# A change to a kernel

A Trainium2 kernel in Tile. Each change is traced through the code before it is run; then its result is given, and at the end why.

## The inputs

From the reference program:

~~~python
D_MODEL = 1024
BATCH = 1
SEQ = 2048
DEPTH = 1
MLA_HEADS = 8
Q_LORA_RANK = 384
KV_LORA_RANK = 128
QK_NOPE_DIM = 64
QK_ROPE_DIM = 32
V_HEAD_DIM = 64
QK_HEAD_DIM = QK_NOPE_DIM + QK_ROPE_DIM
MLA_WIDTH = MLA_HEADS * V_HEAD_DIM
Q_BLOCK = 128
ROPE_THETA = 10000.0
SGU_GROUPS = 8
SGU_GROUP_DIM = 64
SGU_WIDTH = SGU_GROUPS * SGU_GROUP_DIM
CHUNK = 128
RMS_EPS = 1e-6
LN_EPS = 1e-5
DN_ALPHA = (2.0 * DEPTH) ** 0.25
DN_BETA = (8.0 * DEPTH) ** -0.25
IN_SPLITS = (Q_LORA_RANK, KV_LORA_RANK, QK_ROPE_DIM, MLA_WIDTH,
             SGU_WIDTH, SGU_WIDTH, SGU_WIDTH, D_MODEL, D_MODEL)
IN_WIDTH = sum(IN_SPLITS)
kernel_name = "hybrid_mla_sgu_gated_deepnorm"
_first_inputs = setup_inputs
_narrow_inputs = setup_inputs
~~~

The reference program's inputs, by name, type and shape:

~~~text
x: float32 [1, 2048, 1024]
positions: int32 [1, 2048]
w_in: float32 [1, 1024, 4640]
b_in: float32 [1, 4640]
g_q: float32 [1, 384]
w_uq: float32 [1, 384, 8, 96]
g_kv: float32 [1, 128]
w_ukv: float32 [1, 128, 8, 128]
w_oa: float32 [1, 512, 1024]
sgu_ln_g: float32 [1, 512]
sgu_ln_b: float32 [1, 512]
w_s: float32 [1, 8, 128, 128]
b_s: float32 [1, 8, 128]
w_ob: float32 [1, 512, 1024]
w_out: float32 [1, 1024, 1024]
ln_g: float32 [1, 1024]
ln_b: float32 [1, 1024]
~~~

## The kernel

This version passes the check below. Parts that the changes do not touch are left out, as marked.

~~~python
from contextlib import ExitStack
import numpy as np
import concourse.bass as bass
import concourse.tile as tile
from concourse import mybir
from concourse._compat import with_exitstack
F32 = mybir.dt.float32
F32R = mybir.dt.float32r
I32 = mybir.dt.int32
AF = mybir.ActivationFunctionType
ALU = mybir.AluOpType
AX = mybir.AxisListType
PSUM = bass.MemoryType.PSUM
DRAM = bass.MemoryType.DRAM
P = 128
S = 2048
D = 1024
KD = D // P
H = 8
QR, KVR = 384, 128
DN, DR, DV = 64, 32, 64
DH = DN + DR
LAT = QR + KVR + DR
W = 512
C = 512
NT = S // P
SCALE = DH ** -0.5
RMS_EPS = 1e-6
LN_EPS = 1e-5
ALPHA = 2.0 ** 0.25
NEG = -1.0e30
INV_FREQ = [float.fromhex(v) for v in (
# ... lines 33 to 36 left out
    '0x1.0624de0000000p-10', '0x1.26d42c0000000p-11', '0x1.4b96be0000000p-12',
    '0x1.74eea60000000p-13')]
MT_ZA, MT_U, MT_ZB, MT_GA, MT_GB, MT = 0, 4, 8, 12, 20, 28
MT_ORDER = [m for f in range(4) for m in (MT_U + f, MT_ZB + f, MT_ZA + f)] + list(range(MT_GA, MT))
LAG_S, LAG_E, LAG_H, LAG_T, LAG_O = 1500.0, 700.0, 1500.0, 2100.0, 1500.0
FILL = 1.19
@with_exitstack
def hybrid_layer_kernel(ctx, tc, xT, x, pos, invf, w_lat, b_lat, w_v, b_v,
                        w_feat, b_feat, g_q, w_uq, g_kv, w_ukv, sg_g, sg_b,
                        wsT, bsT, w_ab, w_out, ln_g, ln_b, out):
    nc = tc.nc
    act, dve, pool, pe, sp = nc.scalar, nc.vector, nc.gpsimd, nc.tensor, nc.sync
    def split(src, hi, lo):
        act.copy(hi, src)
        dve.tensor_tensor(lo, src, hi.bitcast(F32), op=ALU.subtract)
    def mm3(ps, a, b, first, last):
        mm(ps, a[0], b[0], start=first, stop=False)
        mm(ps, a[0], b[1], start=False, stop=False)
        mm(ps, a[1], b[0], start=False, stop=last)
    def rsqrt(dst, ssum, scale, eps, tmp, half):
        dve.tensor_scalar(tmp, ssum, scale, eps, op0=ALU.mult, op1=ALU.add)
        pool.tensor_tensor(dst, tmp, half, op=ALU.pow)
    keep = [False]
    def inorder(ins):
        if keep[0]:
            tc.keep_in_program_order(ins)
    def mm(*args, **kw):
        inorder(pe.matmul(*args, **kw))
    dram = ctx.enter_context(tc.tile_pool(name="dram", bufs=1, space=DRAM))
    qnd = dram.tile([H // 2, 2 * DN, 2, S], F32, name="qnd")
    qrd = dram.tile([H // 4, 4 * DR, 2, S], F32, name="qrd")
    kd = dram.tile([H // 2, 2 * DN, 2, S], F32, name="kd")
    krd = dram.tile([DR, 2, S], F32, name="krd")
    vd = dram.tile([H, P, NT, 2 * DV], F32, name="vd")
    otd = [dram.tile([W, C], F32, name=f"otd{c}") for c in range(4)]
    mxd = [dram.tile([W, C], F32, name=f"mxd{c}") for c in range(4)]
    gd = [dram.tile([MT, P, C], F32, name=f"gd{c}") for c in range(4)]
    rd = dram.tile([H, S], F32, name="rd")
    cp = ctx.enter_context(tc.tile_pool(name="cp", bufs=1))
    ident = cp.tile([P, P], F32, name="ident")
    dve.memset(ident, 0.0)
    pool.affine_select(out=ident, in_=ident, compare_op=ALU.not_equal, fill=1.0,
                       base=0, pattern=[[-1, P]], channel_multiplier=1)
    mask = cp.tile([P, P], F32, name="mask")
    dve.memset(mask, 0.0)
    pool.affine_select(out=mask, in_=mask, compare_op=ALU.is_ge, fill=NEG,
                       base=0, pattern=[[-1, P]], channel_multiplier=1)
    half = cp.tile([P, 2], F32, name="half")
    dve.memset(half, -0.5)
    bft = cp.tile([P, MT], F32, name="bft")
    bfh = cp.tile([P, MT], F32, name="bfh")
    xp_cm = tc.tile_pool(name="xp", bufs=2, side="right")
    xp = xp_cm.__enter__()
    xs_cm = tc.tile_pool(name="xs", bufs=3, side="right")
    xs = xs_cm.__enter__()
    xT_v = xT.rearrange("(k p) s -> p k s", p=P)
    xt = {}
    def x_pieces(c):
        hi = xp.tile([P, KD, C], F32R, tag="xh", name=f"xh{c}")
        lo = xp.tile([P, KD, C], F32R, tag="xl", name=f"xl{c}")
        xt[c] = (hi, lo)
        for k in range(0, KD, 2):
            st = xs.tile([P, 2, C], F32, tag="st", name="xst")
            sp.dma_start(st, xT_v[:, k:k + 2, c * C:(c + 1) * C])
            for j in range(2):
                yield
                split(st[:, j, :], hi[:, k + j, :], lo[:, k + j, :])
    def load_x(c):
        for _ in x_pieces(c):
            pass
    uctx = ExitStack()
    lctx = ExitStack()
    wp = uctx.enter_context(tc.tile_pool(name="p1w", bufs=1, side="right"))
    wk = uctx.enter_context(tc.tile_pool(name="p1k", bufs=2, side="right"))
    ev = uctx.enter_context(tc.tile_pool(name="p1e", bufs=3, side="right"))
    ps_t = uctx.enter_context(tc.tile_pool(name="p1t", bufs=2, space=PSUM, side="right"))
    ps_u = uctx.enter_context(tc.tile_pool(name="p1u", bufs=3, space=PSUM, side="right"))
    wl_ = lctx.enter_context(tc.tile_pool(name="p1x", bufs=1))
    lt = lctx.enter_context(tc.tile_pool(name="p1y", bufs=2))
    ps_l = lctx.enter_context(tc.tile_pool(name="p1l", bufs=3, space=PSUM))
    wlh = wl_.tile([P, KD, LAT], F32R, name="wlh")
    wll = wl_.tile([P, KD, LAT], F32R, name="wll")
    hi0 = xp.tile([P, KD, C], F32R, tag="xh", name="xh0")
    lo0 = xp.tile([P, KD, C], F32R, tag="xl", name="xl0")
    for k in range(0, KD, 2):
        st = (xs.tile([P, 2, C], F32, tag="st", name="xst") if k < 6 else
              ev.tile([P, 2, C], F32, tag="e", name="xst"))
        ws = wk.tile([P, 2, LAT], F32, tag=("lh", "ll")[k // 2 % 2], name="wst")
        for j in ((0, 1), (1, 2)) if k == 0 else ((0, 2),):
            sp.dma_start(st[:, j[0]:j[1]], xT_v[:, k + j[0]:k + j[1], 0:C])
            sp.dma_start(ws[:, j[0]:j[1]], w_lat[:, k + j[0]:k + j[1], :])
        for j in range(2):
            split(st[:, j, :], hi0[:, k + j, :], lo0[:, k + j, :])
            split(ws[:, j, :], wlh[:, k + j, :], wll[:, k + j, :])
    xt[0] = (hi0, lo0)
    blat = wl_.tile([P, LAT], F32, name="blat")
    sp.dma_start(blat, b_lat.partition_broadcast(P))
    load_x(1)
    cc = wp.tile([P, NT, 16], F32, name="cc")
    sn = wp.tile([P, NT, 16], F32, name="sn")
    ns = wp.tile([P, NT, 16], F32, name="ns")
    posi = wp.tile([P, NT], I32, name="posi")
    sp.dma_start(posi, pos)
    fr = wp.tile([P, 16], F32, name="fr")
    sp.dma_start(fr, invf.partition_broadcast(P))
    posf = wp.tile([P, NT], F32, name="posf")
    tc.keep_in_program_order(dve.tensor_copy(posf, posi))
    ra = wk.tile([P, NT, 16], F32, tag="qr", name="ra")
    rb = wk.tile([P, NT, 16], F32, tag="qw", bufs=1, name="rb")
    dve.tensor_tensor(ra, posf.unsqueeze(2).to_broadcast([P, NT, 16]),
                      fr.unsqueeze(1).to_broadcast([P, NT, 16]), op=ALU.mult)
    MAGIC = 12582912.0
    dve.tensor_scalar(rb, ra, float(1.0 / (2.0 * np.pi)), MAGIC, op0=ALU.mult, op1=ALU.add)
    dve.tensor_scalar(rb, rb, -MAGIC, None, op0=ALU.add)
    C1 = 6.28125
    C2 = float(np.uint32(np.float32(2.0 * np.pi - C1).view(np.uint32) & np.uint32(0xFFFFE000)).view(np.float32))
    C3 = float(np.float32(2.0 * np.pi - C1 - C2))
    for cst in (C1, C2, C3):
        dve.scalar_tensor_tensor(ra, rb, -cst, ra, op0=ALU.mult, op1=ALU.add)
    PI = 3.1415925
    dve.tensor_scalar(ra, ra, PI, -PI, op0=ALU.min, op1=ALU.max)
    act.activation(sn, ra, AF.Sin)
    dve.tensor_scalar(rb, ra, -1.0, None, op0=ALU.mult)
    dve.tensor_tensor(rb, rb, ra, op=ALU.min)
    dve.tensor_scalar(rb, rb, float(np.pi / 2), None, op0=ALU.add)
    act.activation(cc, rb, AF.Sin)
    dve.tensor_scalar(ns, sn, -1.0, None, op0=ALU.mult)
    wqh = wp.tile([P, 3, H * DH], F32R, name="wqh")
    wql = wp.tile([P, 3, H * DH], F32R, name="wql")
    wkh = wp.tile([P, 2 * W], F32R, name="wkh")
    wkl = wp.tile([P, 2 * W], F32R, name="wkl")
    gq = wp.tile([P, 3], F32, name="gq")
    gk = wp.tile([P, 1], F32, name="gk")
    sp.dma_start(gq, g_q)
    sp.dma_start(gk, g_kv)
    tc.keep_in_program_order(dve.tensor_scalar(gq, gq, SCALE, None, op0=ALU.mult))
    for t in range(3):
        st = xs.tile([P, 2, C], F32, tag="st", name="uqs")
        v = st.rearrange("p a b -> p (a b)")[:, :H * DH]
        sp.dma_start(v, w_uq[:, t, :])
        act.activation(v, v, AF.Copy, scale=gq[:, t:t + 1])
        split(v, wqh[:, t, :], wql[:, t, :])
    st = xs.tile([P, 2, C], F32, tag="st", name="uks")
    v = st.rearrange("p a b -> p (a b)")
    sp.dma_start(v, w_ukv)
    act.activation(v, v, AF.Copy, scale=gk)
    split(v, wkh, wkl)
    def rope(dst, src, t0, n, heads, nm):
        def tb(tab):
            a = tab[:, t0:t0 + n, :]
            if heads > 1:
                a = a.to_broadcast([P, heads, 16])
            return a
        m = n * heads
        s4 = src.rearrange("p m (a b) -> p m a b", a=2)
        d4 = dst.rearrange("p m (a b) -> p m a b", a=2)
        t = wk.tile([P, m, 2, 16], F32, tag=f"rt{m}", bufs=1, name=nm)
        for a in range(2):
            dve.tensor_tensor(d4[:, :, a, :], s4[:, :, a, :], tb(cc), op=ALU.mult)
            dve.tensor_tensor(t[:, :, a, :], s4[:, :, 1 - a, :], tb(ns if a == 0 else sn), op=ALU.mult)
        dve.tensor_tensor(d4, d4, t, op=ALU.add)
    krs = {}
    def latent(c, ts):
        xh, xl = xt[c]
        pss = {}
        for n, t in enumerate(ts):
            for h2 in range(2):
                pl, tag = ((ps_l, "l"), (ps_t, "pt"), (ps_u, "u"), (ps_l if h2 else ps_u, "ul"[h2]))[n]
                pss[t, h2] = pl.tile([P, C], F32, tag=tag, name="psl")[:, :272]
        order = ([(k, t, h2) for k in range(KD) for t in ts for h2 in range(2)] if len(ts) > 1
                 else [(k, t, h2) for t in ts for h2 in range(2) for k in range(KD)])
        for k, t, h2 in order:
            tk = slice(t * P, (t + 1) * P)
            cs = slice(h2 * 272, (h2 + 1) * 272)
            mm3(pss[t, h2], (xh[:, k, tk], xl[:, k, tk]),
                (wlh[:, k, cs], wll[:, k, cs]), k == 0, k == KD - 1)
        for t in ts:
            lat = lt.tile([P, LAT], F32, tag="lat", name="lat")
            for h2 in range(2):
                cs = slice(h2 * 272, (h2 + 1) * 272)
                dve.tensor_tensor(lat[:, cs], pss[t, h2], blat[:, cs], op=ALU.add)
            cn = lt.tile([P, QR + KVR], F32, tag="cn", name="cn")
            ss = lt.tile([P, 2], F32, tag="ss", name="ss")
            act.activation(cn[:, :QR], lat[:, :QR], AF.Square, scale=float(QR ** -0.5), accum_out=ss[:, 0:1])
            act.activation(cn[:, QR:], lat[:, QR:QR + KVR], AF.Square, scale=float(KVR ** -0.5),
                           accum_out=ss[:, 1:2])
            rs = lt.tile([P, 2], F32, tag="rs", name="rs")
            rsqrt(rs, ss, 1.0, RMS_EPS, ss, half[:, :2])
            dve.tensor_scalar(cn[:, :QR], lat[:, :QR], rs[:, 0:1], None, op0=ALU.mult)
            dve.tensor_scalar(cn[:, QR:], lat[:, QR:QR + KVR], rs[:, 1:2], None, op0=ALU.mult)
            kr = wk.tile([P, 1, DR], F32, tag="kr", bufs=5, name="kr")
            rope(kr, lat[:, QR + KVR:].unsqueeze(1), 4 * c + t, 1, 1, "krt")
            krs[c, t] = kr
            yield t, cn
    def latent_T(t, cn, lh, ll):
        pt = ps_t.tile([P, 4, P], F32, tag="pt", name="pt")
        for f in range(4):
            pe.transpose(pt[:, f, :], cn[:, f * P:(f + 1) * P], ident)
        tk = slice(t * P, (t + 1) * P)
        split(pt, lh[:, :, tk], ll[:, :, tk])
    def evict(ps, rows, dst):
        e = ev.tile([P, 2, C], F32R, tag="e", name="e")
        split(ps, e[:rows, 0, :], e[:rows, 1, :])
        sp.dma_start(dst, e[:rows].bitcast(F32))
    def up(c, lh, ll):
        tok = slice(c * C, (c + 1) * C)
        pk = ps_t.tile([DR, C], F32, tag="pt", name="pk")
# ... lines 244 to 246 left out
        qrs = ev.tile([P, 2, 2, C], F32R, tag="qrs", bufs=1, name="qrs")
        qrt = {}
        def turn_q(t):
            tk = slice(t * P, (t + 1) * P)
            q2 = qrt.pop(t).rearrange("p h d -> p (h d)")
            pr = ps_t.tile([P, 2, P], F32, tag="pt", name="pr")
            for e in range(2):
                pe.transpose(pr[:, e, :], q2[:, e * P:(e + 1) * P], ident)
            split(pr, qrs[:, :, 0, tk], qrs[:, :, 1, tk])
        for t in range(4):
            tk = slice(t * P, (t + 1) * P)
            ps = ps_u.tile([P, C], F32, tag="u", name="psr")
            for f in range(3):
                mm3(ps[:, :256], (lh[:, f, tk], ll[:, f, tk]),
                    (wqh[:, f, W:], wql[:, f, W:]), f == 0, f == 2)
            qw = wk.tile([P, H, DR], F32, tag="qw", bufs=1, name="qw")
            act.copy(qw, ps[:, :256].rearrange("p (h d) -> p h d", h=H))
            qr = wk.tile([P, H, DR], F32, tag="qr", name="qr")
            rope(qr, qw, 4 * c + t, 1, H, "qrt")
            ps = ps_u.tile([P, C], F32, tag="u", name="psk")
            cs = slice(t * P, (t + 1) * P)
            mm3(ps, (wkh[:, cs], wkl[:, cs]), (lh[:, 3, :], ll[:, 3, :]), True, True)
            evict(ps, P, kd[t, :, :, tok])
            ps = ps_u.tile([P, C], F32, tag="u", name="psv")
            mm3(ps, (lh[:, 3, tk], ll[:, 3, tk]), (wkh[:, W:], wkl[:, W:]), True, True)
            e = ev.tile([P, 2, C], F32R, tag="e", name="ve")
            vt = e.rearrange("p a b -> p (a b)").rearrange("p (h i d) -> p h i d", h=H, i=2)
            split(ps.rearrange("p (h d) -> p h d", h=H), vt[:, :, 0, :], vt[:, :, 1, :])
            sp.dma_start(vd[:, :, 4 * c + t, :].rearrange("h p d -> p h d"),
                         vt.rearrange("p h i d -> p h (i d)").bitcast(F32))
# ... lines 277 to 279 left out
            ps = ps_u.tile([P, C], F32, tag="u", name="psq")
            for f in range(3):
                mm3(ps, (wqh[:, f, cs], wql[:, f, cs]), (lh[:, f, :], ll[:, f, :]), f == 0, f == 2)
            evict(ps, P, qnd[t, :, :, tok])
            if t < 3:
                yield
        turn_q(3)
        for e in range(2):
            sp.dma_start(qrd[e, :, :, tok], qrs[:, e].bitcast(F32))
        yield
    pend = iter(())
    for c in range(4):
        if c > 1:
            load_x(c)
        lh = wk.tile([P, 4, C], F32R, tag="lh", name="lh")
        ll = wk.tile([P, 4, C], F32R, tag="ll", name="ll")
        for ts in ([(0, 1, 2, 3)] if c == 0 else [(0,), (1,), (2,), (3,)]):
            for t, cn in latent(c, ts):
                next(pend, None)
                latent_T(t, cn, lh, ll)
        pend = up(c, lh, ll)
    lctx.close()
    with ExitStack() as ph:
        va = ph.enter_context(tc.tile_pool(name="p2v", bufs=1))
        ps_a = ph.enter_context(tc.tile_pool(name="p2a", bufs=2, space=PSUM))
        wvh = va.tile([P, KD, W], F32R, name="wvh")
        wvl = va.tile([P, KD, W], F32R, name="wvl")
        for k in range(0, KD, 2):
            st = xs.tile([P, 2, W], F32, tag="st", name="wvs")
            sp.dma_start(st, w_v[:, k:k + 2, :])
            for j in range(2):
                split(st[:, j, :], wvh[:, k + j, :], wvl[:, k + j, :])
        bv = va.tile([P, W], F32, name="bv")
        sp.dma_start(bv, b_v.partition_broadcast(P))
        def gelu_v(c, t):
            xh, xl = xt[c]
            tk = slice(t * P, (t + 1) * P)
            ps = ps_a.tile([P, W], F32, tag="a", name="psa")
            for k in range(KD):
                mm3(ps, (xh[:, k, tk], xl[:, k, tk]), (wvh[:, k, :], wvl[:, k, :]),
                    k == 0, k == KD - 1)
            gv = va.tile([P, W], F32, tag="gv", bufs=4, name="gv")
            dve.tensor_tensor(gv, ps, bv, op=ALU.add)
            act.activation(gv, gv, AF.Gelu_apprx_tanh)
            bst = va.tile([P, 6], F32, tag="bst", bufs=2, name="bst")
            mv = va.tile([P, 2], F32, tag="mv", bufs=4, name="mv")
            rs = va.tile([P, 1], F32, tag="rs", bufs=4, name="rs")
            tm = va.tile([P, 1], F32, tag="tm", bufs=2, name="tm")
            dve.bn_stats(bst, gv)
            dve.bn_aggr(mv, bst)
            rsqrt(rs, mv[:, 1:2], 1.0, LN_EPS, tm, half[:, :1])
            return gv, mv, rs
        sp.dma_start(bft, b_feat)
        dve.tensor_scalar(bfh, bft, 0.5, None, op0=ALU.mult)
        early = []
        for t in range(4):
            next(pend, None)
            early.append(gelu_v(2, t))
        assert next(pend, None) is None
        uctx.close()
        fw_cm = tc.tile_pool(name="fw", bufs=2, side="right")
        fw = fw_cm.__enter__()
        psg_cm = tc.tile_pool(name="p3G", bufs=2, space=PSUM, side="right")
        ps_g = psg_cm.__enter__()
        wp = ph.enter_context(tc.tile_pool(name="p2w", bufs=1))
        wk = ph.enter_context(tc.tile_pool(name="p2k", bufs=2))
        ps_m = ph.enter_context(tc.tile_pool(name="p2m", bufs=2, space=PSUM))
        ps_t = ph.enter_context(tc.tile_pool(name="p2t", bufs=2, space=PSUM))
        wsh = wp.tile([P, H, P], F32R, name="wsh")
        wsl = wp.tile([P, H, P], F32R, name="wsl")
        sgg = wp.tile([P, W], F32, name="sgg")
        sgb = wp.tile([P, W], F32, name="sgb")
        def mixer():
            st = xs.tile([P, 2, C], F32, tag="st", name="wsst")
            v = st.rearrange("p a (b d) -> p (a b) d", d=P)
            sp.dma_start(v, wsT)
            pool.affine_select(out=v, in_=v, compare_op=ALU.is_ge, fill=0.0, base=0,
                               pattern=[[0, H], [1, P]], channel_multiplier=-1)
            split(v, wsh, wsl)
            sp.dma_start(sgg, sg_g.partition_broadcast(P))
            sp.dma_start(sgb, sg_b.partition_broadcast(P))
            bs = wp.tile([P, H], F32, name="bs")
            sp.dma_start(bs, bsT)
            ones = wp.tile([P, 2], F32R, name="ones")
            dve.tensor_scalar(ones, half, -2.0, None, op0=ALU.mult)
            rsum = wp.tile([P, H, 2], F32, name="rsum")
            pr = ps_t.tile([P, H, 2], F32, tag="t", name="prs")
            for g in range(H):
                mm(pr[:, g, :], wsh[:, g, :], ones, start=True, stop=False)
                mm(pr[:, g, :], wsl[:, g, :], ones, start=False, stop=True)
            act.copy(rsum, pr)
            for g in range(H):
                ds = slice(g * DV, (g + 1) * DV)
                dve.tensor_scalar(sgb[:, ds], sgb[:, ds], rsum[:, g, 0:1], bs[:, g:g + 1],
                                  op0=ALU.mult, op1=ALU.add)
            dve.tensor_scalar(sgg, sgg, 0.25, None, op0=ALU.mult)
            dve.tensor_scalar(sgb, sgb, 0.25, None, op0=ALU.mult)
        def norm(vh, vl, t, gv, mv, rs):
            dve.tensor_scalar(gv, gv, mv[:, 0:1], rs, op0=ALU.subtract, op1=ALU.mult)
            split(gv, vh[:, t, :], vl[:, t, :])
        def mix(c, vh, vl):
            um = wk.tile([P, 4, W], F32, tag="um", bufs=1, name="um")
            for g2 in range(4):
                pm = ps_m.tile([P, 2, 4, 64], F32, tag="m", name="psm")
                for e in range(2):
                    g = 2 * g2 + e
                    ds = slice(g * 64, (g + 1) * 64)
                    mm3(pm[:, e], (wsh[:, g, :], wsl[:, g, :]),
                        (vh[:, :, ds], vl[:, :, ds]), True, True)
                for e in range(2):
                    g = 2 * g2 + e
                    ds = slice(g * 64, (g + 1) * 64)
                    dve.tensor_tensor(um[:, :, ds], pm[:, e],
                                      sgg[:, ds].unsqueeze(1).to_broadcast([P, 4, 64]), op=ALU.mult)
            for t in range(4):
                dve.tensor_tensor(um[:, t, :], um[:, t, :], sgb, op=ALU.add)
            for m in range(4):
                pt = ps_t.tile([P, C], F32, tag="t", name="ptu")
                for t in range(4):
                    pe.transpose(pt[:, t * P:(t + 1) * P], um[:, t, m * P:(m + 1) * P], ident)
                mo = wk.tile([P, C], F32, tag="mo", name="mo")
                act.copy(mo, pt)
                pool.dma_start(mxd[c][m * P:(m + 1) * P, :], mo)
        pend = None
        for c in (2, 3, 0, 1):
            if c == 0:
                load_x(0)
                load_x(1)
            vh = wk.tile([P, 4, W], F32R, tag="vh", name="vh")
            vl = wk.tile([P, 4, W], F32R, tag="vl", name="vl")
            for t in range(4):
                norm(vh, vl, t, *(early[t] if c == 2 else gelu_v(c, t)))
                if c == 3 and t == 1:
                    mixer()
                if pend and t == 2:
                    mix(*pend)
            pend = (c, vh, vl)
        mix(*pend)
    def gates():
        def weights(m):
            st = xs.tile([P, KD, P], F32, tag="st", name="fst")
            sp.dma_start(st, w_feat[m])
            wh = fw.tile([P, KD, P], F32R, tag="fwh", name="fwh")
            wl = fw.tile([P, KD, P], F32R, tag="fwl", name="fwl")
            for k in range(0, KD, 4):
                split(st[:, k:k + 4, :], wh[:, k:k + 4, :], wl[:, k:k + 4, :])
            return wh, wl
        gu, late = {}, []
        def group(m, c, wh, wl):
            xh, xl = xt[c]
            ps = ps_g.tile([P, C], F32, tag="g", name="psg")
            for k in range(KD):
                mm3(ps, (wh[:, k, :], wl[:, k, :]), (xh[:, k, :], xl[:, k, :]),
                    k == 0, k == KD - 1)
                if k < KD - 1:
                    yield
            o = fw.tile([P, C], F32, tag="fo", name="fo")
            if m >= MT_GA:
                act.activation(o, ps, AF.Tanh, scale=0.5, bias=bfh[:, m:m + 1])
                pool.dma_start(gd[c][m], o)
                yield
                return
            dve.tensor_scalar(o, ps, bft[:, m:m + 1], None, op0=ALU.add)
            late.append(finish(m, c, o))
            next(late[-1])
            yield
        def finish(m, c, o):
            t = fw.tile([P, C], F32, tag="ft", name="ft")
            if MT_U <= m < MT_ZB:
                act.activation(t, o, AF.Square)
                yield
                dve.tensor_scalar(t, t, 0.044715, 1.0, op0=ALU.mult, op1=ALU.add)
                dve.tensor_tensor(t, t, o, op=ALU.mult)
                act.activation(t, t, AF.Tanh, scale=float(np.sqrt(2.0 / np.pi)))
                yield
                g = fw.tile([P, C], F32, tag="gu", bufs=3, name="gu")
                dve.scalar_tensor_tensor(g, t, 1.0, o, op0=ALU.add, op1=ALU.mult)
                gu[m - MT_U, c] = g
            else:
                act.activation(t, o, AF.Tanh, scale=0.5)
                yield
                dve.scalar_tensor_tensor(o, t, 1.0, o, op0=ALU.add, op1=ALU.mult)
                if m >= MT_ZB:
                    dve.tensor_tensor(o, o, gu.pop((m - MT_ZB, c)), op=ALU.mult)
                pool.dma_start(gd[c][m], o)
        for cs2 in ((0, 1), (2, 3)):
            ms_ = [[m] for m in MT_ORDER]
            ms_ = (ms_[:-2] + [ms_[-2] + ms_[-1]] if cs2[0] == 0 else
                   [ms_[0] + ms_[1]] + ms_[2:])
            for ms in ms_:
                w = {m: weights(m) for m in ms}
                for c in cs2:
                    pieces = (x_pieces(2) if c == 1 and ms is ms_[-1] else
                              x_pieces(3) if c == 2 and ms is ms_[0] else iter(()))
                    for m in ms:
                        for n, _ in enumerate(group(m, c, *w[m])):
                            if n % 2 == 0:
                                next(pieces, None)
                            yield
                            late[:] = [f for f in late if next(f, f) is not f]
                    for _ in pieces:
                        pass
    fill = gates()
    for _ in range(48):
        next(fill)
    with ExitStack() as ph:
        kp = ph.enter_context(tc.tile_pool(name="p3k", bufs=2))
        pp = ph.enter_context(tc.tile_pool(name="p3p", bufs=4))
        sm = ph.enter_context(tc.tile_pool(name="p3s", bufs=2))
        ps_s = ph.enter_context(tc.tile_pool(name="p3S", bufs=4, space=PSUM))
        ps_t = ph.enter_context(tc.tile_pool(name="p3T", bufs=1, space=PSUM))
        ps_o = ph.enter_context(tc.tile_pool(name="p3O", bufs=1, space=PSUM))
        def head(h):
            Kh = kp.tile([DH, S], F32R, tag="Kh", name="Kh")
            Kl = kp.tile([DH, S], F32R, tag="Kl", name="Kl")
            Vt = kp.tile([P, NT, 2 * DV], F32R, tag="V", name="V")
            for ks in (slice(0, 512), slice(512, S)) if h == 0 else (slice(0, S),):
                for i, K in enumerate((Kh, Kl)):
                    sp.dma_start(K[:DN, ks].bitcast(F32), kd[h // 2, h % 2 * DN:(h % 2 + 1) * DN, i, ks])
                    sp.dma_start(K[DN:, ks].bitcast(F32), krd[:, i, ks])
            sp.dma_start(Vt.bitcast(F32), vd[h])
            return Kh, Kl, Vt
        class Block:
            def __init__(self, h, qc, hds):
                self.h, self.qc = h, qc
                self.nk = 2 * (qc + 1)
                self.Qt = kp.tile([DH, 2, 256], F32R, tag="Q", name="Q")
                qs = slice(qc * 256, (qc + 1) * 256)
                sp.dma_start(self.Qt[:DN].bitcast(F32), qnd[h // 2, h % 2 * DN:(h % 2 + 1) * DN, :, qs])
                sp.dma_start(self.Qt[DN:].bitcast(F32), qrd[h // 4, h % 4 * DR:(h % 4 + 1) * DR, :, qs])
                if h not in hds:
                    hds[h] = head(h)
                self.Kh, self.Kl, self.Vt = hds[h]
                self.todo = []
                for j in range(2):
# ... lines 515 to 517 left out
                    self.todo += [(j, i, k0, k1 - k0, i == nt - 1)
                                  for i, (k0, k1) in enumerate(zip([0] + ends, ends))]
                self.pr, self.sts, self.turned = [], [], []
                self.kt = self.kv = 0
                self.po = None
            def score(self):
                j, i, k0, n, last = self.todo.pop(0)
                Qh, Ql = (self.Qt[:, e, j * P:(j + 1) * P] for e in range(2))
                if i == 0:
                    self.mx = sm.tile([P, 4], F32, tag="mx", name="mx")
                    self.nm = sm.tile([P, 1], F32, tag="nm", name="nm")
                ps = ps_s.tile([P, 512], F32, tag="s", name="pss")
# ... lines 530 to 540 left out
                if last:
                    if i > 0:
                        dve.tensor_reduce(self.nm, self.mx[:, :i + 1], axis=AX.X, op=ALU.max, negate=True)
                    pr = pp.tile([P, S], F32, tag="p", name="pr")
# ... lines 545 to 550 left out
            def turn(self):
                k = self.kt
                pt = ps_t.tile([P, 2, 256], F32, tag="t", name="pt")
                ph_ = pp.tile([P, 2, 256], F32R, tag="ph", bufs=2, name="ph")
                pl_ = pp.tile([P, 2, 256], F32R, tag="pl", bufs=2, name="pl")
# ... lines 556 to 571 left out
            def product(self, lo):
                k, ph_, pl_ = self.turned.pop(0) if lo else self.turned[0]
                if k == 0 and not lo:
                    self.po = ps_o.tile([P, 256], F32, tag="o", name="po")
                po, nk = self.po, self.nk
                for i in range(2):
                    q0 = P if (k == nk - 2 and i == 1) else 0
                    mm(po[:, q0:], self.Vt[:, k + i, :], (pl_ if lo else ph_)[:, i, q0:],
                       start=not lo and k + i == 0, stop=lo and k + i == nk - 1)
                self.kv += 2 * lo
                if self.kv == nk:
                    o1 = sm.tile([DV, 256], F32, tag="o1", name="o1")
                    o2 = sm.tile([DV, 256], F32, tag="o2", name="o2")
                    with tc.high_priority():
                        act.copy(o1, po[DV:, :])
                        dve.tensor_tensor(o2, po[:DV, :], o1, op=ALU.add)
                    pool.dma_start(otd[self.qc // 2][self.h * DV:(self.h + 1) * DV,
                                                     self.qc % 2 * 256:(self.qc % 2 + 1) * 256], o2)
                return 2 * 109.0
        ls = sm.tile([P, H, NT, 4], F32, tag="ls", bufs=1, name="ls")
        dve.memset(ls, 0.0)
        keep[0] = True
# ... lines 594 to 602 left out
        def block(n):
            if n < len(order) and blocks[n] is None:
                h, qc = order[n]
                if n % 8 == 1 and h + 1 < H:
                    hds[h + 1] = head(h + 1)
                blocks[n] = Block(h, qc, hds)
# ... lines 609 to 650 left out
        l1 = sm.tile([P, H * NT], F32, tag="l1", bufs=1, name="l1")
        dve.tensor_reduce(l1, ls.rearrange("p h b i -> p (h b) i"), axis=AX.X, op=ALU.add)
        dve.tensor_scalar(l1, l1, 2.0, None, op0=ALU.mult)
        pl1 = ps_t.tile([P, P], F32, tag="t", name="pl1")
        pe.transpose(pl1, l1, ident)
        r1 = sm.tile([P, P], F32, tag="r1", bufs=1, name="r1")
        dve.reciprocal(r1, pl1)
        sp.dma_start(rd.rearrange("h (b q) -> (h b) q", q=P), r1)
        for _ in fill:
            pass
        keep[0] = False
# ... lines 662 to 665 left out
    with ExitStack() as ph:
        wa = ph.enter_context(tc.tile_pool(name="p4a", bufs=2))
        yp = ph.enter_context(tc.tile_pool(name="p4y", bufs=1))
        mp = ph.enter_context(tc.tile_pool(name="p4m", bufs=1))
        wk = ph.enter_context(tc.tile_pool(name="p4k", bufs=2))
        wp = ph.enter_context(tc.tile_pool(name="p4w", bufs=1))
        ps_a = ph.enter_context(tc.tile_pool(name="p4A", bufs=2, space=PSUM))
        ps_o = ph.enter_context(tc.tile_pool(name="p4o", bufs=3, space=PSUM))
        woh = wp.tile([P, KD, D], F32R, name="woh")
        wol = wp.tile([P, KD, D], F32R, name="wol")
        lng = wp.tile([P, D], F32, name="lng")
        lnb = wp.tile([P, D], F32, name="lnb")
        def load_wout(k):
            st = wa.tile([P, 2, 4, P], F32, tag="wst", name="wost")
            v = st.rearrange("p a b c -> p (a b c)")
            sp.dma_start(v, w_out[:, k, :])
            split(v, woh[:, k, :], wol[:, k, :])
        for c in range(4):
            tok = slice(c * C, (c + 1) * C)
            yah = yp.tile([P, 4, C], F32R, tag="yah", name="yah")
            yal = yp.tile([P, 4, C], F32R, tag="yal", name="yal")
            ybh = yp.tile([P, 4, C], F32R, tag="ybh", name="ybh")
            ybl = yp.tile([P, 4, C], F32R, tag="ybl", name="ybl")
            for f in range(4):
                fs = slice(f * P, (f + 1) * P)
                y = wa.tile([P, C], F32, tag="y", name="y")
                z = wa.tile([P, C], F32, tag="z", name="zb")
# ... lines 693 to 696 left out
            for f in range(4):
                fs = slice(f * P, (f + 1) * P)
                o = wa.tile([P, C], F32, tag="o", name="o")
                z = wa.tile([P, C], F32, tag="z", name="z")
                r = wa.tile([P, C], F32, tag="r", name="r")
# ... lines 702 to 708 left out
            mh = mp.tile([P, KD, C], F32R, tag="mh", name="mh")
            ml = mp.tile([P, KD, C], F32R, tag="ml", name="ml")
            for m in range(8):
                st = wa.tile([P, 2, 4, P], F32, tag="wst", name="wabst")
                sp.dma_start(st, w_ab[m])
                wh = wa.tile([P, 2, 4, P], F32R, tag="wh", name="wabh")
                wl = wa.tile([P, 2, 4, P], F32R, tag="wl", name="wabl")
                split(st, wh, wl)
                ga = wa.tile([P, C], F32, tag="ga", name="ga")
                gb = wa.tile([P, C], F32, tag="gb", name="gb")
                sp.dma_start(ga, gd[c][MT_GA + m])
                sp.dma_start(gb, gd[c][MT_GB + m])
                pb = ps_a.tile([P, C], F32, tag="b", name="pb")
                pa = ps_a.tile([P, C], F32, tag="a", name="pa")
# ... lines 723 to 735 left out
            for t in range(4):
                tk = slice(t * P, (t + 1) * P)
                row = slice(c * C + t * P, c * C + (t + 1) * P)
                xr = wk.tile([P, D], F32, tag="xr", name="xr")
                sp.dma_start(xr, x[row, :])
                bst = wk.tile([P, 2, 6], F32, tag="bst", name="bst")
                for n in range(2):
                    ns_ = slice(n * 512, (n + 1) * 512)
                    po = ps_o.tile([P, 512], F32, tag="o", name="po4")
# ... lines 745 to 749 left out
                mv = wk.tile([P, 2], F32, tag="mv", name="mv")
                rs = wk.tile([P, 1], F32, tag="rs", name="rs")
                tm = wk.tile([P, 1], F32, tag="tm", name="tm")
# ... lines 753 to 794 left out
_INS = ["xT", "x", "pos", "invf", "w_lat", "b_lat", "w_v", "b_v", "w_feat", "b_feat",
        "g_q", "w_uq", "g_kv", "w_ukv", "sg_g", "sg_b", "wsT", "bsT", "w_ab", "w_out", "ln_g", "ln_b"]
def kernel(**inputs):
# ... lines 798 to 802 left out
    for name in _INS:
        a = laid[name]
        arrays[f"in_{name}_dram"] = a
        args.append(nc.dram_tensor(f"in_{name}_dram", a.shape, mybir.dt.from_np(a.dtype), kind="ExternalInput").ap())
    args.append(nc.dram_tensor("out_0_dram", (S, D), F32, kind="ExternalOutput").ap())
# ... lines 808 to 812 left out
~~~

## The check

Each version is built for the chip and then run in the instruction-level simulator with its race detector on. The run must end, and the outputs must be finite and agree with the reference within bounds. A version can fail by a data race, a semaphore race, a deadlock, NaN or inf, wrong values, a read of memory that it has not written, or a refusal by the build. The simulator fills memory that was never written with NaN and refuses most reads of bytes that still belong to an earlier tile. Tile gives a tile its slot at its first write; tiles of one tag take their slots in the order in which the code first writes them, while other ready work may be reordered; a deadlock over slots is found when the kernel is built. The race detector takes semaphore waits and drains, with what follows from them, as order. Queue order serves between TensorE's matmuls and transposes, except in the row-tile case below; on another engine it does not order a compute instruction's write after an earlier compute instruction's read, whatever the distance. It also counts as data races, when nothing orders them, two engines on one PSUM bank and 32-partition quadrant, reads included; two matmuls from different row tiles of one tiling mode into one bank and quadrant; and two Pool instructions in which different Q7 cores both read or both write the same 16 partitions, the cores being counted from each operand's start partition. A wait on an engine's compute instruction covers its earlier compute instructions. Most reads of SBUF or PSUM bytes last written under another tensor's name are refused, padding included.

## Change 1, to the kernel above

~~~diff
--- before.py
+++ after.py
@@ -37,9 +37,9 @@
     '0x1.0624de0000000p-10', '0x1.26d42c0000000p-11', '0x1.4b96be0000000p-12',
     '0x1.74eea60000000p-13')]
 MT_ZA, MT_U, MT_ZB, MT_GA, MT_GB, MT = 0, 4, 8, 12, 20, 28
-MT_ORDER = [m for f in range(4) for m in (MT_U + f, MT_ZB + f, MT_ZA + f)] + list(range(MT_GA, MT))
+MT_ORDER = [m for f in range(4) for m in (MT_U + f, MT_ZB + f, MT_ZA + f)]
 LAG_S, LAG_E, LAG_H, LAG_T, LAG_O = 1500.0, 700.0, 1500.0, 2100.0, 1500.0
-FILL = 1.19
+FILL = 0.46
 @with_exitstack
 def hybrid_layer_kernel(ctx, tc, xT, x, pos, invf, w_lat, b_lat, w_v, b_v,
                         w_feat, b_feat, g_q, w_uq, g_kv, w_ukv, sg_g, sg_b,
@@ -91,16 +91,19 @@
     xs = xs_cm.__enter__()
     xT_v = xT.rearrange("(k p) s -> p k s", p=P)
     xt = {}
-    def x_pieces(c):
-        hi = xp.tile([P, KD, C], F32R, tag="xh", name=f"xh{c}")
-        lo = xp.tile([P, KD, C], F32R, tag="xl", name=f"xl{c}")
-        xt[c] = (hi, lo)
-        for k in range(0, KD, 2):
+    def x_half(c, f):
+        xt.setdefault(c, {})[f] = tuple(xp.tile([P, 4, C], F32R, tag=f"x{f}{e}", name=f"x{f}{e}{c}") for e in range(2))
+    def xk(c, k):
+        return tuple(x[:, k % 4, :] for x in xt[c][k // 4])
+    def x_pieces(c, halves=(0, 1)):
+        for f in halves:
+            x_half(c, f)
+        for k in range(4 * halves[0], 4 * halves[-1] + 4, 2):
             st = xs.tile([P, 2, C], F32, tag="st", name="xst")
             sp.dma_start(st, xT_v[:, k:k + 2, c * C:(c + 1) * C])
             for j in range(2):
                 yield
-                split(st[:, j, :], hi[:, k + j, :], lo[:, k + j, :])
+                split(st[:, j, :], *xk(c, k + j))
     def load_x(c):
         for _ in x_pieces(c):
             pass
@@ -116,8 +119,8 @@
     ps_l = lctx.enter_context(tc.tile_pool(name="p1l", bufs=3, space=PSUM))
     wlh = wl_.tile([P, KD, LAT], F32R, name="wlh")
     wll = wl_.tile([P, KD, LAT], F32R, name="wll")
-    hi0 = xp.tile([P, KD, C], F32R, tag="xh", name="xh0")
-    lo0 = xp.tile([P, KD, C], F32R, tag="xl", name="xl0")
+    x_half(0, 0)
+    x_half(0, 1)
     for k in range(0, KD, 2):
         st = (xs.tile([P, 2, C], F32, tag="st", name="xst") if k < 6 else
               ev.tile([P, 2, C], F32, tag="e", name="xst"))
@@ -126,9 +129,8 @@
             sp.dma_start(st[:, j[0]:j[1]], xT_v[:, k + j[0]:k + j[1], 0:C])
             sp.dma_start(ws[:, j[0]:j[1]], w_lat[:, k + j[0]:k + j[1], :])
         for j in range(2):
-            split(st[:, j, :], hi0[:, k + j, :], lo0[:, k + j, :])
+            split(st[:, j, :], *xk(0, k + j))
             split(ws[:, j, :], wlh[:, k + j, :], wll[:, k + j, :])
-    xt[0] = (hi0, lo0)
     blat = wl_.tile([P, LAT], F32, name="blat")
     sp.dma_start(blat, b_lat.partition_broadcast(P))
     load_x(1)
@@ -197,7 +199,6 @@
         dve.tensor_tensor(d4, d4, t, op=ALU.add)
     krs = {}
     def latent(c, ts):
-        xh, xl = xt[c]
         pss = {}
         for n, t in enumerate(ts):
             for h2 in range(2):
@@ -208,7 +209,7 @@
         for k, t, h2 in order:
             tk = slice(t * P, (t + 1) * P)
             cs = slice(h2 * 272, (h2 + 1) * 272)
-            mm3(pss[t, h2], (xh[:, k, tk], xl[:, k, tk]),
+            mm3(pss[t, h2], tuple(x[:, tk] for x in xk(c, k)),
                 (wlh[:, k, cs], wll[:, k, cs]), k == 0, k == KD - 1)
         for t in ts:
             lat = lt.tile([P, LAT], F32, tag="lat", name="lat")
@@ -312,11 +313,10 @@
         bv = va.tile([P, W], F32, name="bv")
         sp.dma_start(bv, b_v.partition_broadcast(P))
         def gelu_v(c, t):
-            xh, xl = xt[c]
             tk = slice(t * P, (t + 1) * P)
             ps = ps_a.tile([P, W], F32, tag="a", name="psa")
             for k in range(KD):
-                mm3(ps, (xh[:, k, tk], xl[:, k, tk]), (wvh[:, k, :], wvl[:, k, :]),
+                mm3(ps, tuple(x[:, tk] for x in xk(c, k)), (wvh[:, k, :], wvl[:, k, :]),
                     k == 0, k == KD - 1)
             gv = va.tile([P, W], F32, tag="gv", bufs=4, name="gv")
             dve.tensor_tensor(gv, ps, bv, op=ALU.add)
@@ -337,10 +337,6 @@
             early.append(gelu_v(2, t))
         assert next(pend, None) is None
         uctx.close()
-        fw_cm = tc.tile_pool(name="fw", bufs=2, side="right")
-        fw = fw_cm.__enter__()
-        psg_cm = tc.tile_pool(name="p3G", bufs=2, space=PSUM, side="right")
-        ps_g = psg_cm.__enter__()
         wp = ph.enter_context(tc.tile_pool(name="p2w", bufs=1))
         wk = ph.enter_context(tc.tile_pool(name="p2k", bufs=2))
         ps_m = ph.enter_context(tc.tile_pool(name="p2m", bufs=2, space=PSUM))
@@ -415,6 +411,154 @@
                     mix(*pend)
             pend = (c, vh, vl)
         mix(*pend)
+    with ExitStack() as ph:
+        xq = ph.enter_context(tc.tile_pool(name="p2s", bufs=1))
+        xr = ph.enter_context(tc.tile_pool(name="p2r", bufs=1))
+        dw = ph.enter_context(tc.tile_pool(name="p2W", bufs=7))
+        dt = ph.enter_context(tc.tile_pool(name="p2d", bufs=2))
+        ps_d = ph.enter_context(tc.tile_pool(name="p2D", bufs=1, space=PSUM))
+        keep[0] = True
+        QUADS = [(MT_GA + m, MT_GB + m) for m in range(8)]
+        NPROD = 7
+        b, d = (xp.tile([P, 4, C], F32, tag=f"x0{e}", name=f"xsum{e}") for e in range(2))
+        def sums(c0, c1, have):
+            def raw(c, f, r=None):
+                if r is None:
+                    r = xr.tile([P, 4, C], F32, tag="a" if c == c0 else "c", name="xraw")
+                for j in range(0, 4, 2):
+                    sp.dma_start(r[:, j:j + 2], xT_v[:, 4 * f + j:4 * f + j + 2, c * C:(c + 1) * C])
+                return r
+            def halves(src, hi, lo):
+                for j in range(4):
+                    split(src[:, j, :], hi[:, j, :], lo[:, j, :])
+            def new(n):
+                return tuple(xq.tile([P, 4, C], F32R, tag=f"s{n}{e}", name=f"s{n}{e}") for e in range(2))
+            def combine(out, a, b, op):
+                for j in range(4):
+                    pool.tensor_tensor(out[:, j, :], a[:, j, :], b[:, j, :], op=op)
+            a = raw(c0, 0)
+            if have:
+                yield xt[c0][0]
+            else:
+                halves(a, *xt[c0][0])
+                yield xt[c0][0]
+            c = raw(c1, 1)
+            if have:
+                yield xt[c1][1]
+            else:
+                halves(c, *xt[c1][1])
+                yield xt[c1][1]
+            raw(c1, 0, b)
+            combine(d, b, c, ALU.add)
+            s = new(1)
+            halves(d, *s)
+            yield s
+            combine(b, a, b, ALU.subtract)
+            s = new(3)
+            halves(b, *s)
+            yield s
+            combine(d, d, a, ALU.subtract)
+            s = new(2)
+            halves(d, *s)
+            yield s
+            a = raw(c0, 1)
+            if have:
+                yield xt[c0][1]
+            else:
+                halves(a, *xt[c0][1])
+                yield xt[c0][1]
+            combine(d, a, d, ALU.subtract)
+            s = new(4)
+            halves(d, *s)
+            yield s
+        def columns(m1, m2):
+            st = []
+            for m in (m1, m2):
+                s = xs.tile([P, KD, P], F32, tag="st", name="dst")
+                sp.dma_start(s, w_feat[m])
+                st.append(s)
+            yield
+            w11, w21, w12, w22 = st[0][:, :4], st[0][:, 4:], st[1][:, :4], st[1][:, 4:]
+            def cut(v):
+                hi = dw.tile([P, 4, P], F32R, tag="wh", name="dwh")
+                lo = dw.tile([P, 4, P], F32R, tag="wl", name="dwl")
+                split(v, hi, lo)
+                return hi, lo
+            t1, t2, t4 = (dt.tile([P, 4, P], F32, tag=f"t{n}", bufs=1, name=f"t{n}") for n in (1, 2, 4))
+            pool.tensor_tensor(t1, w12, w11, op=ALU.subtract)
+            pool.tensor_tensor(t2, w22, t1, op=ALU.subtract)
+            pool.tensor_tensor(t4, w21, t2, op=ALU.subtract)
+            pool.tensor_tensor(w12, w22, w12, op=ALU.subtract)
+            for v in (w11, t4, t1, w12, t2, w21, w22):
+                yield cut(v)
+        def product(ps, w, x, more=False):
+            for j in range(4):
+                for i, (a, b) in enumerate(((0, 0), (0, 1), (1, 0))):
+                    mm(ps, w[a][:, j, :], x[b][:, j, :], start=not more and j == 0 and i == 0,
+                       stop=j == 3 and i == 2, skip_group_check=more)
+        def out_of(src, c, m, add=None):
+            o = dt.tile([P, C], F32, tag="o", bufs=3, name="do")
+            if add is None:
+                act.activation(o, src, AF.Tanh, scale=0.5, bias=bfh[:, m:m + 1])
+            else:
+                dve.tensor_tensor(o, src, add, op=ALU.add)
+                act.activation(o, o, AF.Tanh, scale=0.5, bias=bfh[:, m:m + 1])
+            pool.dma_start(gd[c][m], o)
+        work = [(c01, q) for c01 in ((0, 1), (2, 3)) for q in QUADS]
+        cols = columns(*work[0][1])
+        next(cols)
+        ws = [next(cols) for _ in range(NPROD)]
+        xg = sums(0, 1, True)
+        xc = []
+        for n, ((c0, c1), (m1, m2)) in enumerate(work):
+            cols, ws2 = None, []
+            if n + 1 < len(work):
+                cols = columns(*work[n + 1][1])
+                next(cols)
+            turn = n + 1 < len(work) and work[n + 1][0] != (c0, c1)
+            xg2, xc2 = None, []
+            if turn:
+                xt.update({c0 + 2: xt.pop(c0), c1 + 2: {1: xt.pop(c1)[1]}})
+                xg2 = sums(*work[n + 1][0], False)
+            def step(i, ps, more=False):
+                if len(xc) <= i:
+                    xc.append(next(xg))
+                product(ps, ws[i], xc[i], more)
+                if cols:
+                    ws2.append(next(cols))
+                if turn:
+                    xc2.append(next(xg2))
+            A = ps_d.tile([P, C], F32, tag="A", bufs=2, name="dA")
+            step(0, A)
+            u2 = dt.tile([P, C], F32, tag="u2", name="du2")
+            act.copy(u2, A)
+            E = ps_d.tile([P, C], F32, tag="E", name="dE")
+            step(1, E)
+            B5 = ps_d.tile([P, C], F32, tag="D", bufs=2, name="dD")
+            step(2, B5)
+            B7 = ps_d.tile([P, C], F32, tag="C", name="dC")
+            step(3, B7)
+            B6 = ps_d.tile([P, C], F32, tag="B", name="dB")
+            step(4, B6)
+            dve.tensor_tensor(u2, B6, u2, op=ALU.add)
+            u3 = dt.tile([P, C], F32, tag="u3", name="du3")
+            dve.tensor_tensor(u3, B7, u2, op=ALU.add)
+            out_of(B5, c1, m2, u3)
+            step(5, A, True)
+            out_of(A, c0, m1)
+            out_of(E, c1, m1, u3)
+            step(6, B5, True)
+            out_of(B5, c0, m2, u2)
+            ws = ws2
+            if turn:
+                xc = xc2
+        keep[0] = False
+        for _ in x_pieces(3, (0,)):
+            pass
+    fw_cm = tc.tile_pool(name="fw", bufs=2, side="right")
+    fw = fw_cm.__enter__()
+    psg_cm = tc.tile_pool(name="p3G", bufs=2, space=PSUM, side="right")
+    ps_g = psg_cm.__enter__()
     def gates():
         def weights(m):
             st = xs.tile([P, KD, P], F32, tag="st", name="fst")
@@ -426,19 +570,13 @@
             return wh, wl
         gu, late = {}, []
         def group(m, c, wh, wl):
-            xh, xl = xt[c]
             ps = ps_g.tile([P, C], F32, tag="g", name="psg")
             for k in range(KD):
-                mm3(ps, (wh[:, k, :], wl[:, k, :]), (xh[:, k, :], xl[:, k, :]),
+                mm3(ps, (wh[:, k, :], wl[:, k, :]), xk(c, k),
                     k == 0, k == KD - 1)
                 if k < KD - 1:
                     yield
             o = fw.tile([P, C], F32, tag="fo", name="fo")
-            if m >= MT_GA:
-                act.activation(o, ps, AF.Tanh, scale=0.5, bias=bfh[:, m:m + 1])
-                pool.dma_start(gd[c][m], o)
-                yield
-                return
             dve.tensor_scalar(o, ps, bft[:, m:m + 1], None, op0=ALU.add)
             late.append(finish(m, c, o))
             next(late[-1])
@@ -462,15 +600,15 @@
                 if m >= MT_ZB:
                     dve.tensor_tensor(o, o, gu.pop((m - MT_ZB, c)), op=ALU.mult)
                 pool.dma_start(gd[c][m], o)
-        for cs2 in ((0, 1), (2, 3)):
+        for cs2 in ((2, 3), (0, 1)):
             ms_ = [[m] for m in MT_ORDER]
-            ms_ = (ms_[:-2] + [ms_[-2] + ms_[-1]] if cs2[0] == 0 else
+            ms_ = (ms_[:-2] + [ms_[-2] + ms_[-1]] if cs2[0] == 2 else
                    [ms_[0] + ms_[1]] + ms_[2:])
             for ms in ms_:
                 w = {m: weights(m) for m in ms}
                 for c in cs2:
-                    pieces = (x_pieces(2) if c == 1 and ms is ms_[-1] else
-                              x_pieces(3) if c == 2 and ms is ms_[0] else iter(()))
+                    pieces = (x_pieces(0) if c == 3 and ms is ms_[-1] else
+                              x_pieces(1) if c == 0 and ms is ms_[0] else iter(()))
                     for m in ms:
                         for n, _ in enumerate(group(m, c, *w[m])):
                             if n % 2 == 0:
~~~

### Trace

1. The hunks, in order:
 - `MT_ORDER` drops 12..27; `FILL` becomes 0.46.
 - x is held as halves, tags x00, x01, x10, x11, two slots each; `xk(c, k)` picks one.
 - Start-up, `latent`, `gelu_v` and `group` read through `xk`.
 - The pools `fw` and `p3G` open later.
 - A new phase opens `p2s`, `p2r`, `p2W`, `p2d` and PSUM pool `p2D`. It computes gate columns 12..27 with seven products per 2x2 block and reuses x00/x01 for `b`, `d`.
 - `group` loses its gate branch; chunk pairs run (2,3), then (0,1).

2. Halves: `x_half(0,0)` and `x_half(0,1)` fill `xt[0]`. For k=0, 3, 4, 7 `xk` gives half 0 index 0, half 0 index 3, half 1 index 0, half 1 index 3. The split loop writes all eight indices before use. A second `load_x(0)` replaces the stale entries through `[f] =`. Each half is 4·512·4 = 8192 bytes, so `xp` stays at 65536 bytes.

3. Is the seven-product algebra right? Let a,b,c,d = w11,w21,w12,w22 and p,q,s,r = x(c0,0), x(c1,0), x(c0,1), x(c1,1). The weights come out as a, b-d+c-a, c-a, d-c, d-c+a, b, d. `t1` reads old `w12` before `w12` is overwritten. `sums` yields p, r, q+r, p-q, q+r-p, s, s-q-r+p, matching steps 0..6.

4. Outputs. `u2` = (d-c+a)(q+r-p)+ap, and `u3` = `u2`+(d-c)(p-q) = dr-cr+aq+ar.
 - `B5`+`u3` adds cq+cr-aq-ar, giving cq+dr: m2, c1.
 - `E`+`u3` adds br-dr+cr-ar, giving aq+br: m1, c1.
 - `A` = ap+bs: m1, c0.
 - `B5`+`u2` after step 6 is dq+dr-dp+cp+ds-dq-dr+dp = cp+ds: m2, c0.
 All four go to matching `gd[c][m]`. The bias is `bfh` with scale 0.5, as before. Operands are fp32 sums split into hi and lo, so only rounding grows modestly.

5. PSUM: A 2, E 1, D 2, C 1, B 1 make 7 banks; the earlier pools are closed and `p3G` opens afterwards. Does `step(5, A, True)` accumulate correctly? Step 0's first matmul has start set and sets the bits over [P, 512]. `act.copy(u2, A)` does not change bits, as the Trainium skill's PSUM page says of ScalarE and VectorE, and no other start enters that bank. The same holds for `B5` in step 6. The bank reads precede the second accumulation in the code, so Tile orders them; bank-level tracking covers engine pairs.

6. Operand legality: `dve.tensor_tensor(u2, B6, u2)` and `out_of` take one PSUM input each. `pool.tensor_tensor` works only on SBUF tiles, all from partition 0, so each Q7 core keeps its own partitions. `b` and `d` never feed a matmul directly. `skip_group_check` is a builder argument whose handling is not printed.

7. Weight slots: `p2W` has seven per tag. The seven cuts before n=0 fill them. In trip n, step i runs `product` on `ws[i]` and only then `next(cols)`, so new cut i needs the slot whose last read was just emitted. At n=15 `cols` is None. `st` has three slots and `columns` holds two; the previous pair is finished by step 6 of the preceding trip. `t1`, `t2`, `t4` with one slot each are reallocated at the next trip's step 0, after the last cuts of the old ones. No cycle.

8. Where do `b` and `d` live? x00 and x01 hold x(0, half 0) and x(1, half 0). The former is read until n=7 and is then rewritten as chunk 2. The latter's last reader is `gelu_v(1, 3)`. `b` is first written at n=0 step 2. Would it wait on the older tile? That would be a deadlock under strict rotation, but slots come from a free pool, and the chunk 1 half is released by then. This is the sharpest dependence of the design. x(1, half 0) is not read again: `b` gets a fresh DMA in `raw(c1, 0, b)`.

9. The turn at n=7: `xt.update` renames x(0) to key 2 and x(1) half 1 to key 3. Step 0 reads the old p, then `next(xg2)` writes chunk 2 there. Step 1 treats r likewise. Steps 2, 3, 4 read s1, s3, s2 before `new(1)`, `new(3)`, `new(2)`; step 5 reads s before its rewrite, and step 6 reads s4 before `new(4)`. With one slot per tag each release has only earlier readers. `xr` tag "a" is reused after `combine(d, d, a)`. `xc2` gets seven entries, so n=8..15 call no `sums` generator.

10. After the phase: `x_pieces(3, (0,))` allocates the missing half once `b` and `d` have been read, and writes k=0..3. `xt[2]` and `xt[3]` are complete before `gates()`.

11. SBUF in the new phase, bytes per partition: xp 65536, xs 12288, p2s 65536, p2r 16384, p2W 28672, p2d 6144+4096+4096+6144 = 20480. The sum is 208896. `cp` adds 512+512+32+128+128 = 1312, giving 210208. The limit is 224 KiB less 16 KiB, about 208 KiB, leaving about 2,600. It fits.

12. Gates: for (2,3) the last item is [ZB3, ZA3], with two `fw` slots and 16 yields. `next(pieces)` is called 8 times, and the trailing loop finishes `x_pieces(0)`. Chunk 2's last read precedes it. `x_pieces(1)` during c=0 replaces chunk 3, already done. The final group is now ZA3: its `finish` has one step left, run by the `late` update after the last yield, so its DMA is emitted at the latest when `for _ in fill` drains. `gu` is set by three advances before ZB pops it.

13. `FILL` only changes pacing; its use is in lines left out, and the remainder is drained explicitly.

14. Weighing: the algebra, accumulation, rename and space all close. The riskiest access is the first write of `b` in x00, closed by allocation from the free pool after `gelu_v(1, 3)`; a smaller risk is the margin of about 2,600 bytes. The forecast is a pass.

Verdict before the run: it passes the check (chance of passing: 82 in 100).

### Result

The version passed the check.

## Why change 1 passed

A near version deadlocked:

~~~text
DeadlockException: Deadlock detected!
Tile x100_2944 (needed by I-2960, InstTensorCopy from kernel.py::50) is waiting for a slot of tag 'x10' of pool 'xp' (bufs=2); all of that tag's slots are held by x102_1103, x103_1665.
Tile xst_2980 (needed by I-2981, InstDMACopy from kernel.py::103) is waiting for a slot of tag 'st' of pool 'xs' (bufs=3); all of that tag's slots are held by xst_2958, xst_2964, xst_2974.
Tile x001_2970 (needed by I-2976, InstTensorCopy from kernel.py::50) is waiting for a slot of tag 'x00' of pool 'xp' (bufs=2); all of that tag's slots are held by x000_2942, x002_1101.
[cut]
~~~

From that version to this one (the hunks that bear on the fault; 2 others are left out):

~~~diff
--- before.py
+++ after.py
@@ -421,7 +421,9 @@
         QUADS = [(MT_GA + m, MT_GB + m) for m in range(8)]
         NPROD = 7
-        def sums(c0, c1):
-            def raw(pool_, tag, c, f):
-                r = pool_.tile([P, 4, C], F32, tag=tag, name="xraw")
+        b, d = (xp.tile([P, 4, C], F32, tag=f"x0{e}", name=f"xsum{e}") for e in range(2))
+        def sums(c0, c1, have):
+            def raw(c, f, r=None):
+                if r is None:
+                    r = xr.tile([P, 4, C], F32, tag="a" if c == c0 else "c", name="xraw")
                 for j in range(0, 4, 2):
                     sp.dma_start(r[:, j:j + 2], xT_v[:, 4 * f + j:4 * f + j + 2, c * C:(c + 1) * C])
@@ -435,21 +437,17 @@
                 for j in range(4):
                     pool.tensor_tensor(out[:, j, :], a[:, j, :], b[:, j, :], op=op)
-            have = c0 in xt and c1 in xt
-            a = raw(xr, "a", c0, 0)
+            a = raw(c0, 0)
             if have:
                 yield xt[c0][0]
             else:
-                x_half(c0, 0)
                 halves(a, *xt[c0][0])
                 yield xt[c0][0]
-            c = raw(xr, "c", c1, 1)
+            c = raw(c1, 1)
             if have:
                 yield xt[c1][1]
             else:
-                x_half(c1, 1)
                 halves(c, *xt[c1][1])
                 yield xt[c1][1]
-            b = raw(xp, "x00", c1, 0)
-            d = xp.tile([P, 4, C], F32, tag="x01", name="xsum")
+            raw(c1, 0, b)
             combine(d, b, c, ALU.add)
             s = new(1)
@@ -522,6 +519,6 @@
             xg2, xc2 = None, []
             if turn:
-                del xt[c0], xt[c1]
-                xg2 = sums(*work[n + 1][0])
+                xt.update({c0 + 2: xt.pop(c0), c1 + 2: {1: xt.pop(c1)[1]}})
+                xg2 = sums(*work[n + 1][0], False)
             def step(i, ps, more=False):
                 if len(xc) <= i:
~~~

The tightest place is the turn at n=7. `xt` still has keys 2 and 3 from phase 1, although `load_x(0)` and `load_x(1)` have since had to take those slots. `xt.update({c0 + 2: xt.pop(c0), c1 + 2: {1: xt.pop(c1)[1]}})` overwrites both keys with live tiles of chunks 0 and 1. `sums(*work[n + 1][0], False)` then refills them through `halves`.

The near version ran `del xt[c0], xt[c1]` and computed `have = c0 in xt and c1 in xt`. For (2, 3) that is true through the stale keys, so it yields `xt[2][0]`, `xt[3][1]` and `xt[2][1]` to products in the late phase. Their release then has to follow those reads, while the earlier reload of chunks 0 and 1 needs their slots.

The message fits exactly: `x002_1101`, `x102_1103` and `x103_1665` are holders, and `x100_2944` and `x001_2970` wait. No x003 tile is listed as a holder: half 0 of chunk 3 is not yielded, and `x000_2942` has a slot. The waiting `xst_2980` is likely a consequence.

The deciding rule, a slot is held until the tile's last reader, comes from the message and Tile's releases. In the passing version `b` and `d` take the x00 and x01 slots that half 0 of chunk 1 leaves after `gelu_v(1, 3)`.

On a chip. No chip run of this version is shown, and a pass in the simulator leaves that open.

The trace in hindsight. The forecast was right. Step 9 decided the turn: it followed the rename and the order of product then overwrite, but did not note that keys 2 and 3 already held phase 1 tiles, which is the fault of the near version. Step 14 ranked the first write of `b` as riskiest instead; step 8's account of it is sound, and the run settles that doubt. Recounted: the seven products give the four outputs, PSUM uses 7 banks, and SBUF comes to 210208 bytes with about 2,600 left. The pass also settles the open handling of `skip_group_check` in step 6. Step 13 rested on left-out lines.

To carry over. When a Python dict of tiles outlives several reloads and a change picks its path by key membership, list which tile each key names at that point. A late read through a stale key keeps a slot that an earlier-written reload needs.
